# Hybrid block of differential and forgetting attention with gated branches

A Trainium2 kernel in Tile, and a series of changes to it. Each change is traced through the code, then its result is given.

The kernel normalises x, transposes it into the split high and low tiles `hT`, and projects the values into DRAM scratch and the forget gates into `fg`. Eight attention units follow, four differential and four with forget sums: TensorE forms scores and products, VectorE, ScalarE and GpSimd do the softmax and the splits, and the next unit's projections are placed between row groups as fill tasks. The gates of all column blocks but the first and the output projection then run as seven-product block multiplications in `wino`, with branch products merged into `mg` between them. Most matmul operands are kept as a rounded part plus a remainder, so that three or four products stand for one. Pools with tags and a fixed number of buffers hold all tiles; a tile keeps its slot until its last access, and the framework derives all semaphores from the accesses.

## The inputs

The reference program's inputs, by name, type and shape:

~~~text
x: float32 [1, 1024, 1024]
g_pre: float32 [1, 1024]
w_in: float32 [1, 1024, 6152]
b_forget: float32 [1, 8]
lambda_q1: float32 [1, 64]
lambda_k1: float32 [1, 64]
lambda_q2: float32 [1, 64]
lambda_k2: float32 [1, 64]
g_subln: float32 [1, 128]
w_branch: float32 [1, 2, 512, 1024]
w_out: float32 [1, 1024, 1024]
g_post: float32 [1, 1024]
~~~

## The kernel

This version passes the check below.

~~~python
import math
from contextlib import ExitStack
import concourse.bass as bass
import concourse.tile as tile
from concourse import mybir
from concourse.masks import make_identity
from concourse._compat import with_exitstack
F32 = mybir.dt.float32
F32R = mybir.dt.float32r
BF16 = mybir.dt.bfloat16
AF = mybir.ActivationFunctionType
ALU = mybir.AluOpType
PSUM = bass.MemoryType.PSUM
DRAM = bass.MemoryType.DRAM
P = 128
S = 1024
D = 1024
KT = D // P
NB = S // P
CH = 512
NEG = -1.0e30
SKEW = 1
RAWG = ()
YORD = ((), ((0, 0),), ((0, 1), (1, 0)), ((1, 1), (2, 0)), ((2, 1), (4, 0), (4, 1)),
        ((3, 0), (5, 0), (5, 1)), ((3, 1), (6, 0), (6, 1), (7, 0), (7, 1)), ())
ZFILL = ((0,), (1,), (2,), (3,), (4,), (), (5,), (6, 7))
BIG = 3.0e38
EPS = 1e-6
SUB_EPS = 1e-5
LAM_INIT = 0.8 - 0.6 * math.exp(-0.3 * 0)
QA, KA_, VA, ZA, QB, KB_, VB, ZB, GT = 0, 512, 1024, 1544, 2056, 2568, 3080, 3592, 4104
def f32(ap):
    return ap.bitcast(F32)
@with_exitstack
def tile_hybrid_block(
    ctx: ExitStack,
    tc: tile.TileContext,
    x: bass.AP,
    g_pre: bass.AP,
    w_in: bass.AP,
    b_forget: bass.AP,
    lq1: bass.AP,
    lk1: bass.AP,
    lq2: bass.AP,
    lk2: bass.AP,
    g_subln: bass.AP,
    w_branch: bass.AP,
    w_out: bass.AP,
    g_post: bass.AP,
    cos_t: bass.AP,
    sin_t: bass.AP,
    out: bass.AP,
):
    nc = tc.nc
    x2 = x[0]
    w = w_in[0]
    wb = w_branch[0]
    wo = w_out[0]
    out2 = out[0]
    const = ctx.enter_context(tc.tile_pool(name="const", bufs=1))
    small = ctx.enter_context(tc.tile_pool(name="small", bufs=4))
    dram = ctx.enter_context(tc.tile_pool(name="dram", bufs=1, space=DRAM))
    hpool = ctx.enter_context(tc.tile_pool(name="hpool", bufs=1))
    wpool = ctx.enter_context(tc.tile_pool(name="wpool", bufs=2))
    ident = const.tile([P, P], F32, name="ident")
    make_identity(nc, ident)
    identb = const.tile([P, P], BF16, name="identb")
    nc.vector.tensor_copy(identb, ident)
    maskb = const.tile([P, P], BF16, name="maskb")
    nc.gpsimd.memset(maskb, NEG)
    nc.gpsimd.affine_select(
        out=maskb, in_=maskb, pattern=[[1, P]], base=0, channel_multiplier=-1,
        compare_op=ALU.is_gt, fill=0.0,
    )
    mhalf = const.tile([P, 1], F32, name="mhalf")
    nc.gpsimd.memset(mhalf, -0.5)
    bf_bc = const.tile([P, 8], F32, name="bf_bc")
    gsub = const.tile([P, 1], F32, name="gsub")
    nlam = const.tile([P, 1], F32, name="nlam")
    fg = const.tile([P, NB, 8], F32, name="fg")
    hT = [[[hpool.tile([P, 4, CH], F32R, tag=f"h{part}{kh}{sh}", name=f"hT{part}{kh}{sh}")
            for sh in range(2)] for kh in range(2)] for part in range(2)]
    vb_d = dram.tile([S, 4, 256], F32, name="vb_d")
    va_d = dram.tile([S, 4, 256], F32, name="va_d")
    cum_d = dram.tile([8, S], F32, name="cum_d")
    y_d = [dram.tile([P, S], F32, name=f"y_d{t}") for t in range(8)]
    g_d = [[dram.tile([P, S], F32, name=f"g_d{d}_{b}") for b in range(2)] for d in range(KT)]
    z_d = [dram.tile([P, S], F32, name=f"z_d{t}") for t in range(8)]
    def rstd_of(dst, ss, n, eps):
        nc.gpsimd.tensor_scalar(dst, ss, 1.0 / n, eps, op0=ALU.mult, op1=ALU.add)
        nc.gpsimd.tensor_tensor(dst, dst, mhalf, op=ALU.pow)
    bigs = ExitStack()
    big = bigs.enter_context(tc.tile_pool(name="big", bufs=3))
    with ExitStack() as st:
        vw = st.enter_context(tc.tile_pool(name="vw", bufs=1))
        xp = st.enter_context(tc.tile_pool(name="xp", bufs=2))
        tps = st.enter_context(tc.tile_pool(name="tps", bufs=2, space=PSUM))
        pv1 = st.enter_context(tc.tile_pool(name="pv1", bufs=2, space=PSUM))
        g_row = vw.tile([1, D], F32, name="g_row")
        nc.sync.dma_start(g_row, g_pre[0:1])
        one1 = vw.tile([1, P], F32, name="one1")
        nc.gpsimd.memset(one1, 1.0)
        g_bc = vw.tile([P, D], F32, name="g_bc")
        for half in range(2):
            hs = slice(half * CH, (half + 1) * CH)
            tp = tps.tile([P, CH], F32, tag="tp", name=f"gbc{half}")
            nc.tensor.matmul(tp, lhsT=one1, rhs=g_row[:, hs], start=True, stop=True)
            nc.scalar.copy(g_bc[:, hs], tp)
        wv_hi = [None] * KT
        wv_lo = [None] * KT
        def load_wv(k):
            raw = xp.tile([P, 1032], F32, tag="wvraw", name=f"wvraw{k}", bufs=3)
            nc.sync.dma_start(raw[:, 0:512], w[k * P:(k + 1) * P, VB:VB + 512])
            nc.sync.dma_start(raw[:, 512:1032], w[k * P:(k + 1) * P, VA:VA + 520])
            wv_hi[k] = vw.tile([P, 1032], F32R, name=f"wvhi{k}")
            wv_lo[k] = vw.tile([P, 1032], F32R, name=f"wvlo{k}")
            for a, b in ((0, 512), (512, 1032)):
                nc.gpsimd.tensor_scalar(
                    wv_hi[k][:, a:b], raw[:, a:b], 1.0, 1.0, op0=ALU.mult, op1=ALU.mult)
                nc.vector.tensor_tensor(
                    wv_lo[k][:, a:b], raw[:, a:b], wv_hi[k][:, a:b], op=ALU.subtract)
        def x_block(i):
            xs = wpool.tile([P, D], F32, tag="wraw", name=f"xs{i}")
            nc.sync.dma_start(xs, x2[i * P:(i + 1) * P, :])
            xg = xp.tile([P, D], F32, tag="xg", name=f"xg{i}", bufs=2)
            ss = small.tile([P, 1], F32, tag="ss", name=f"ss{i}")
            nc.scalar.activation(xg, xs, AF.Square, accum_out=ss)
            rs = small.tile([P, 1], F32, tag="rs", name=f"rs{i}")
            rstd_of(rs, ss, D, EPS)
            for half in range(2):
                hs = slice(half * CH, (half + 1) * CH)
                nc.vector.scalar_tensor_tensor(
                    xg[:, hs], xs[:, hs], rs, g_bc[:, hs], op0=ALU.mult, op1=ALU.mult)
                tp = tps.tile([P, CH], F32, tag="tp", name=f"xt{i}_{half}")
                for q in range(4):
                    k = half * 4 + q
                    nc.tensor.transpose(tp[:, q * P:(q + 1) * P], xg[:, k * P:(k + 1) * P], ident)
                sl = slice(i % 4 * P, (i % 4 + 1) * P)
                tv = tp.rearrange("p (k s) -> p k s", k=4)
                hh, hl = (hT[part][half][i // 4][:, :, sl] for part in range(2))
                nc.scalar.copy(hh, tv)
                nc.vector.tensor_tensor(hl, tv, hh, op=ALU.subtract)
        def v_block(i):
            sl = slice(i * P, (i + 1) * P)
            hs = slice(i % 4 * P, (i % 4 + 1) * P)
            chunks = ((0, 512), (512, 768), (768, 1032))
            ps = [
                pv1.tile([P, CH], F32, tag=f"v{n}", name=f"pv{i}_{n}")[:, 0:b - a]
                for n, (a, b) in enumerate(chunks)
            ]
            for n, (a, b) in enumerate(chunks):
                first = True
                for k in range(KT):
                    for hp, wt in ((0, wv_hi), (0, wv_lo), (1, wv_hi)):
                        nc.tensor.matmul(
                            ps[n], lhsT=hT[hp][k // 4][i // 4][:, k % 4, hs], rhs=wt[k][:, a:b],
                            start=first, stop=(k == KT - 1 and hp == 1))
                        first = False
            sb = wpool.tile([P, 4, 256], F32R, tag="whi", name=f"vbs{i}")
            p0 = ps[0].rearrange("p (h c) -> p h c", h=4)
            nc.scalar.copy(sb[:, :, 0:128], p0)
            nc.vector.tensor_tensor(sb[:, :, 128:256], p0, sb[:, :, 0:128], op=ALU.subtract)
            nc.sync.dma_start(vb_d[sl], f32(sb))
            sa = wpool.tile([P, 8, 128], F32R, tag="wlo", name=f"vas{i}")
            for n, hh in ((1, 0), (2, 4)):
                pa = ps[n][:, 0:256].rearrange("p (h c) -> p h c", h=4)
                nc.scalar.copy(sa[:, hh:hh + 4, 0:64], pa)
                nc.vector.tensor_tensor(
                    sa[:, hh:hh + 4, 64:128], pa, sa[:, hh:hh + 4, 0:64], op=ALU.subtract)
            nc.vector.tensor_tensor(fg[:, i, :], ps[2][:, 256:264], bf_bc, op=ALU.add)
            nc.sync.dma_start(va_d[sl].rearrange("s a (b c) -> s (a b) c", b=2), f32(sa))
        x_block(0)
        for k in range(KT):
            load_wv(k)
            if k in (2, 5):
                x_block(1 if k == 2 else 2)
        nc.sync.dma_start(bf_bc, b_forget[0:1].to_broadcast([P, 8]))
        for i in range(NB):
            if i + 3 < NB:
                x_block(i + 3)
            v_block(i)
    def load_w(name, src, hi_act=False, lo_pool=False, pieces=None):
        raw = wpool.tile([P, KT, P], F32, tag="wraw", name=f"raw_{name}")
        for ks, piece in pieces or [(slice(0, KT), src)]:
            nc.sync.dma_start(raw[:, ks], piece)
        hi = wpool.tile([P, KT, P], F32R, tag="whi", name=f"hi_{name}")
        lo = wpool.tile([P, KT, P], F32R, tag="wlo", name=f"lo_{name}")
        if hi_act:
            nc.scalar.copy(hi, raw)
        else:
            nc.gpsimd.tensor_scalar(hi, raw, 1.0, 1.0, op0=ALU.mult, op1=ALU.mult)
        eng = nc.gpsimd if lo_pool else nc.vector
        eng.tensor_tensor(lo, raw, hi, op=ALU.subtract)
        return hi, lo
    def w_cols(c0):
        return w[:, c0:c0 + P].rearrange("(k p) n -> p k n", p=P)
    def project(ps, wt, c):
        hi, lo = wt
        for k in range(KT):
            for a, h in ((hi, 0), (hi, 1), (lo, 0)):
                nc.tensor.matmul(
                    ps, lhsT=a[:, k, :], rhs=hT[h][k // 4][c][:, k % 4, :],
                    start=(k == 0 and a is hi and h == 0), stop=(k == KT - 1 and a is lo))
    with ExitStack() as st:
        qk = st.enter_context(tc.tile_pool(name="qk", bufs=2))
        pp = st.enter_context(tc.tile_pool(name="pp", bufs=5))
        ptp = st.enter_context(tc.tile_pool(name="ptp", bufs=3))
        stg = st.enter_context(tc.tile_pool(name="stg", bufs=2))
        pj = st.enter_context(tc.tile_pool(name="pj", bufs=2, space=PSUM))
        sps = st.enter_context(tc.tile_pool(name="sps", bufs=3, space=PSUM))
        tps = st.enter_context(tc.tile_pool(name="tps2", bufs=2, space=PSUM))
        yps = st.enter_context(tc.tile_pool(name="yps", bufs=1, space=PSUM))
        nc.sync.dma_start(gsub, g_subln.rearrange("o p -> p o"))
        nc.gpsimd.tensor_scalar(gsub, gsub, 1.0 - LAM_INIT, 1.0, op0=ALU.mult, op1=ALU.mult)
        cosT = big.tile([P, S], F32, tag="big", name="cosT")
        nc.sync.dma_start(cosT, cos_t)
        sinT = big.tile([P, S], F32, tag="big", name="sinT")
        nc.sync.dma_start(sinT, sin_t)
        dmask = big.tile([P, S], F32, tag="big", name="dmask")
        nc.gpsimd.memset(dmask, 0.0)
        nc.gpsimd.affine_select(
            out=dmask[:, S - P:S], in_=dmask[:, S - P:S], pattern=[[-1, P]], base=0,
            channel_multiplier=1, compare_op=ALU.is_ge, fill=NEG,
        )
        def unit_proj(u):
            diff = u < 4
            t = u if diff else u - 4
            qc, kc = (QB, KB_) if diff else (QA, KA_)
            T = {}
            for n in ("TA", "TB", "KA", "KB", "KC"):
                T[n] = qk.tile([P, S], F32R, tag=n, name=f"{n}{u}")
            def rope(ps, c, nm):
                sl = slice(c * CH, (c + 1) * CH)
                raw = stg.tile([P, CH], F32, tag="raw", name=f"raw{nm}", bufs=3)
                nc.scalar.copy(raw, ps)
                sw = stg.tile([P, CH], F32, tag="sw", name=f"sw{nm}")
                for b in range(4):
                    o = b ^ 1
                    nc.sync.dma_start(sw[b * 32:(b + 1) * 32, :], raw[o * 32:(o + 1) * 32, :])
                nc.vector.tensor_tensor(raw, raw, cosT[:, sl], op=ALU.mult)
                nc.gpsimd.tensor_tensor(sw, sw, sinT[:, sl], op=ALU.mult)
                nc.vector.tensor_tensor(raw, raw, sw, op=ALU.add)
                return raw
            def q_chunk(wt, c):
                sl = slice(c * CH, (c + 1) * CH)
                ps = pj.tile([P, CH], F32, tag="pj", name=f"pq{u}_{c}")
                project(ps, wt, c)
                src = rope(ps, c, f"q{u}_{c}") if diff else ps
                TA, TB = T["TA"], T["TB"]
                nc.scalar.copy(TA[0:64, sl], src[0:64])
                nc.vector.tensor_tensor(TA[64:128, sl], src[0:64], TA[0:64, sl], op=ALU.subtract)
                nc.scalar.copy(TB[64:128, sl], src[64:128])
                nc.vector.tensor_tensor(TB[0:64, sl], src[64:128], TB[64:128, sl], op=ALU.subtract)
            def k_chunk(wt, c):
                sl = slice(c * CH, (c + 1) * CH)
                ps = pj.tile([P, CH], F32, tag="pj", name=f"pk{u}_{c}")
                project(ps, wt, c)
                src = rope(ps, c, f"k{u}_{c}") if diff else ps
                A, B, C = T["KA"], T["KB"], T["KC"]
                nc.scalar.copy(A[0:64, sl], src[0:64])
                nc.scalar.copy(B[64:128, sl], src[64:128])
                nc.vector.tensor_tensor(C[0:64, sl], src[0:64], A[0:64, sl], op=ALU.subtract)
                nc.vector.tensor_tensor(C[64:128, sl], src[64:128], B[64:128, sl], op=ALU.subtract)
                nc.sync.dma_start(f32(A[64:128, sl]), f32(A[0:64, sl]))
                nc.sync.dma_start(f32(B[0:64, sl]), f32(B[64:128, sl]))
            box = {}
            def mk(kind, c, c0):
                def run():
                    if kind not in box:
                        box[kind] = load_w(f"{kind}{u}", w_cols(c0))
                    (q_chunk if kind == "q" else k_chunk)(box[kind], c)
                return run
            tasks = [mk("k", 0, kc + t * P), mk("q", 0, qc + t * P),
                     mk("k", 1, kc + t * P), mk("q", 1, qc + t * P)]
            return T, tasks
        def z_tasks(t):
            return spill_tasks(f"z{t}", (ZA + t * P) if t < 4 else (ZB + (t - 4) * P), z_d[t])
        def spill_tasks(nm, c0, dst):
            box = {}
            def mk(c):
                def run():
                    if not box:
                        box[0] = load_w(nm, w_cols(c0))
                    ps = pj.tile([P, CH], F32, tag="pj", name=f"p{nm}_{c}")
                    project(ps, box[0], c)
                    zs = stg.tile([P, CH], F32, tag="raw", name=f"s{nm}_{c}", bufs=3)
                    nc.scalar.copy(zs, ps)
                    nc.sync.dma_start(dst[:, c * CH:(c + 1) * CH], zs)
                return run
            return [mk(0), mk(1)]
        def pieces(i):
            n = (i + 1) * P
            if n <= CH:
                return [(0, n)]
            if n == 5 * P:
                return [(0, 3 * P), (3 * P, n)]
            return [(0, CH), (CH, n)]
        def s_row(T, m, i, bias, boff, pe_mask, nm):
            A, B = (T["TA"], T["KA"]) if m == 0 else (T["TB"], T["KB"])
            rows = slice(0, 64) if m == 0 else slice(64, 128)
            C = T["KC"]
            n = (i + 1) * P
            qs = slice(i * P, (i + 1) * P)
            pr = pp.tile([P, S], F32, tag="P", name=f"P{nm}_{m}_{i}")
            mx = small.tile([P, 2], F32, tag="mx", name=f"mx{nm}_{m}_{i}", bufs=8)
            pcs = pieces(i)
            for j, (a, b) in enumerate(pcs):
                ps = sps.tile([P, CH], F32, tag="S", name=f"S{nm}_{m}_{i}_{j}")[:, 0:b - a]
                last = j == len(pcs) - 1
                nc.tensor.matmul(ps, lhsT=A[:, qs], rhs=B[:, a:b], start=True, stop=False)
                nc.tensor.matmul(ps, lhsT=A[rows, qs], rhs=C[rows, a:b], start=False,
                                 stop=not (last and pe_mask))
                if last and pe_mask:
                    nc.tensor.matmul(ps[:, b - a - P:b - a], lhsT=identb, rhs=maskb,
                                     start=False, stop=True)
                nc.vector.tensor_tensor_reduce(
                    out=pr[:, a:b], in0=ps, in1=bias[:, boff + a:boff + b], scale=-0.125,
                    scalar=BIG if j == 0 else mx[:, j - 1:j], op0=ALU.add, op1=ALU.min,
                    accum_out=mx[:, j:j + 1])
            le = small.tile([P, 1], F32, tag="l", name=f"l{nm}_{m}_{i}", bufs=8)
            nc.scalar.activation(pr[:, 0:n], pr[:, 0:n], AF.Exp,
                                 bias=mx[:, len(pcs) - 1:len(pcs)], scale=-1.0, accum_out=le)
            nc.vector.reciprocal(le, le)
            return pr, le
        def av(rows, g, vt, hoff, fox, evac, nm):
            yp = yps.tile([P, 2 * P], F32, tag="y", name=f"yp{nm}")
            parts = {}
            def trans(jj):
                pt = tps.tile([P, CH], F32, tag="tp", name=f"pt{nm}_{jj}")
                ph = ptp.tile([P, CH], F32R, tag="ph", name=f"ph{nm}_{jj}")
                pl = ptp.tile([P, CH], F32R, tag="pl", name=f"pl{nm}_{jj}")
                blocks = [(2 * jj, 0), (2 * jj, 1), (2 * jj + 1, 0), (2 * jj + 1, 1)]
                if jj == g:
                    del blocks[2]
                for o, (j, r) in enumerate(blocks):
                    nc.tensor.transpose(
                        pt[:, o * P:(o + 1) * P], rows[2 * g + r][:, j * P:(j + 1) * P], ident)
                n = len(blocks) * P
                nc.scalar.copy(ph[:, 0:n], pt[:, 0:n])
                nc.vector.tensor_tensor(pl[:, 0:n], pt[:, 0:n], ph[:, 0:n], op=ALU.subtract)
                parts[jj] = ph, pl
            def prod(jj):
                ph, pl = parts[jj]
                for j in (2 * jj, 2 * jj + 1):
                    if fox:
                        v = vt[:, j, hoff:hoff + P]
                        prods = ((v, ph), (v, pl))
                    else:
                        v = vt[:, j, 0:P]
                        prods = ((v, ph), (vt[:, j, P:2 * P], ph), (v, pl))
                    odd = j % 2
                    if not odd:
                        o, src = yp, slice(0, 2 * P)
                    elif jj == g:
                        o, src = yp[:, P:2 * P], slice(2 * P, 3 * P)
                    else:
                        o, src = yp, slice(2 * P, 4 * P)
                    for n, (a, b) in enumerate(prods):
                        nc.tensor.matmul(
                            o, lhsT=a, rhs=b[:, src], start=(j == 0 and n == 0),
                            stop=(odd == 1 and jj == g and n == len(prods) - 1))
            for jj in range(g + 1 + SKEW):
                if jj <= g:
                    trans(jj)
                if jj >= SKEW:
                    prod(jj - SKEW)
            evac(yp)
        def unit_attn(u, T):
            diff = u < 4
            t = u if diff else u - 4
            vt = qk.tile([P, NB, 256], F32R, tag="V", name=f"V{u}")
            src = (vb_d if diff else va_d)[:, t, :].rearrange("(b p) c -> p b c", p=P)
            cb = []
            groups = []
            def load():
                nc.sync.dma_start(f32(vt), src)
                if not diff:
                    for m in range(2):
                        b = big.tile([P, S], F32, tag="big", name=f"cb{u}_{m}")
                        h = 2 * t + m
                        nc.sync.dma_start(b, cum_d[h:h + 1, :].to_broadcast([P, S]))
                        cb.append(b)
            if diff:
                def row(i, rows):
                    boff = S - (i + 1) * P
                    p1, l1 = s_row(T, 0, i, dmask, boff, False, f"d{u}")
                    p2, l2 = s_row(T, 1, i, dmask, boff, False, f"d{u}")
                    n = (i + 1) * P
                    nc.vector.tensor_tensor(l2, l2, nlam, op=ALU.mult)
                    nc.gpsimd.tensor_scalar(
                        p2[:, 0:n], p2[:, 0:n], l2, 1.0, op0=ALU.mult, op1=ALU.mult)
                    nc.vector.scalar_tensor_tensor(
                        p1[:, 0:n], p1[:, 0:n], l1, p2[:, 0:n], op0=ALU.mult, op1=ALU.add)
                    rows[i] = p1
                def evac(g):
                    def run(yp):
                        ys = stg.tile([P, 2 * P], F32, tag="ys", name=f"ys{u}_{g}")
                        nc.scalar.copy(ys, yp)
                        nc.sync.dma_start(y_d[u][:, g * 2 * P:(g + 1) * 2 * P], ys)
                    return run
                for g in range(NB // 2):
                    rows = {}
                    groups.append((
                        4 * g + 3,
                        [lambda i=i, rows=rows: row(i, rows) for i in (2 * g, 2 * g + 1)],
                        lambda g=g, rows=rows: av(rows, g, vt, 0, False, evac(g), f"d{u}_{g}")))
            else:
                ysb = {}
                def row(m, i, rows):
                    p1, l1 = s_row(T, m, i, cb[m], 0, True, f"f{u}")
                    n = (i + 1) * P
                    nc.gpsimd.tensor_scalar(
                        p1[:, 0:n], p1[:, 0:n], l1, 1.0, op0=ALU.mult, op1=ALU.mult)
                    rows[i] = p1
                def evac(m, g):
                    def run(yp):
                        if m == 0:
                            ysb[g] = stg.tile([P, 2 * P], F32, tag="ys", name=f"ys{u}_{g}")
                        tmp = stg.tile([P, 2 * P], F32, tag="yt", name=f"yt{u}_{m}_{g}", bufs=1)
                        nc.scalar.copy(tmp[64:128], yp[64:128])
                        nc.vector.tensor_tensor(
                            ysb[g][64 * m:64 * m + 64], yp[0:64], tmp[64:128], op=ALU.add)
                        if m == 1:
                            nc.sync.dma_start(y_d[u][:, g * 2 * P:(g + 1) * 2 * P], ysb[g])
                    return run
                for g in range(NB // 2):
                    for m in range(2):
                        rows = {}
                        groups.append((
                            4 * g + 3,
                            [lambda m=m, i=i, rows=rows: row(m, i, rows) for i in (2 * g, 2 * g + 1)],
                            lambda m=m, g=g, rows=rows: av(
                                rows, g, vt, m * P, True, evac(m, g), f"f{u}_{m}_{g}")))
            return load, groups
        lt = pp.tile([P, 4, 64], F32, tag="P", name="lt")
        for n, v in enumerate((lq1, lk1, lq2, lk2)):
            nc.sync.dma_start(lt[:, n, :], v[0:1].to_broadcast([P, 64]))
        le = small.tile([P, 2], F32, tag="le", name="le", bufs=1)
        for n in range(2):
            nc.vector.tensor_tensor(
                lt[:, 2 * n, :], lt[:, 2 * n, :], lt[:, 2 * n + 1, :], op=ALU.mult)
            nc.vector.tensor_reduce(
                out=le[:, n:n + 1], in_=lt[:, 2 * n, :], axis=mybir.AxisListType.X, op=ALU.add)
        nc.scalar.activation(le, le, AF.Exp)
        nc.vector.tensor_tensor(nlam, le[:, 1:2], le[:, 0:1], op=ALU.subtract)
        nc.vector.tensor_scalar(nlam, nlam, -LAM_INIT, None, op0=ALU.add)
        def forget_sums():
            fgf = fg.rearrange("p a b -> p (a b)")
            fs = pp.tile([P, 4, 64], F32, tag="P", name="fs")
            fn, fe, fu, fc = (fs[:, n, :] for n in range(4))
            nc.vector.tensor_scalar(fn, fgf, -1.0, None, op0=ALU.mult)
            nc.vector.tensor_tensor(fn, fn, fgf, op=ALU.min)
            nc.scalar.activation(fe, fn, AF.Exp)
            nc.vector.tensor_scalar(fu, fe, 1.0, None, op0=ALU.add)
            nc.vector.tensor_scalar(fc, fu, -1.0, None, op0=ALU.add)
            nc.vector.tensor_tensor(fc, fe, fc, op=ALU.subtract)
            nc.scalar.activation(fn, fu, AF.Ln)
            nc.vector.reciprocal(fu, fu)
            nc.vector.tensor_tensor(fc, fc, fu, op=ALU.mult)
            nc.vector.tensor_tensor(fn, fn, fc, op=ALU.add)
            nc.vector.tensor_scalar(fe, fgf, 0.0, None, op0=ALU.min)
            nc.vector.tensor_tensor(fe, fe, fn, op=ALU.subtract)
            lf = pp.tile([8, S], F32, tag="P", name="lf")
            cum = pp.tile([8, S], F32, tag="P", name="cum")
            ones8 = pp.tile([8, S], F32, tag="P", name="ones8")
            nc.gpsimd.memset(ones8, 1.0)
            for half in range(2):
                tp = tps.tile([P, CH], F32, tag="tp", name=f"ft{half}")
                for q in range(4):
                        b = half * 4 + q
                        nc.tensor.transpose(tp[0:8, q * P:(q + 1) * P], fe[:, b * 8:(b + 1) * 8], ident)
                nc.scalar.copy(lf[:, half * CH:(half + 1) * CH], tp[0:8, :])
            nc.vector.tensor_tensor_scan(cum, ones8, lf, initial=0.0, op0=ALU.mult, op1=ALU.add)
            nc.vector.tensor_scalar(cum, cum, -8.0, None, op0=ALU.mult)
            nc.sync.dma_start(cum_d, cum)
        T, tasks = unit_proj(0)
        for tk in tasks:
            tk()
        pend = None
        for u in range(8):
            load, groups = unit_attn(u, T)
            if u == 1:
                forget_sums()
            load()
            fill = []
            if u + 1 < 8:
                T, tasks = unit_proj(u + 1)
                fill += tasks
            for t in ZFILL[u]:
                fill += z_tasks(t)
            total = sum(s[0] for s in groups)
            done, nf = 0, 0
            for n, (wgt, rws, prd) in enumerate(groups):
                for r in rws:
                    r()
                if pend:
                    pend()
                pend = prd
                done += wgt
                while nf < len(fill) and nf < len(fill) * done / total:
                    fill[nf]()
                    nf += 1
        pend()
    bigs.close()
    gw = ExitStack()
    wx = gw.enter_context(tc.tile_pool(name="wx", bufs=2))
    tmp = gw.enter_context(tc.tile_pool(name="tmp", bufs=8))
    ydp = gw.enter_context(tc.tile_pool(name="ydp", bufs=1))
    xst = ExitStack()
    xps = xst.enter_context(tc.tile_pool(name="xps", bufs=8, space=PSUM))
    onesr = wx.tile([P, P], F32R, tag="onesr", name="onesr", bufs=1)
    nc.gpsimd.tensor_scalar(onesr, ident, 0.0, 1.0, op0=ALU.mult, op1=ALU.add)
    epsb = wx.tile([P, 1], F32, tag="epsb", name="epsb", bufs=1)
    nc.gpsimd.memset(epsb, SUB_EPS)
    def split(dst, src, eng=nc.vector):
        hi, lo = dst[:, 0], dst[:, 1]
        nc.scalar.copy(hi, src)
        eng.tensor_tensor(lo, src, hi, op=ALU.subtract)
    opn = [0]
    def left_operands(nm, a11, a12, a21, a22):
        comb = {}
        def combine(name, x, y, op):
            if name not in comb:
                comb[name] = wx.tile([P, 4, P], F32, tag="comb", name=f"{name}_{nm}", bufs=4)
                nc.gpsimd.tensor_tensor(comb[name], x, y, op=op)
            return comb[name]
        def s1():
            return combine("S1", a21, a22, ALU.add)
        def s2():
            return combine("S2", s1(), a11, ALU.subtract)
        def get(m):
            v = {1: lambda: a11, 2: lambda: a12, 4: lambda: a22, 5: s1, 6: s2,
                 3: lambda: combine("S4", a12, s2(), ALU.subtract),
                 7: lambda: combine("S3", a11, a21, ALU.subtract)}[m]()
            pool, tag = ((wpool, "whi"), (wpool, "wlo"), (wx, "wop"))[opn[0] % 3]
            opn[0] += 1
            t = pool.tile([P, 2, 4, P], F32R, tag=tag, name=f"a{m}_{nm}")
            split(t, v, nc.gpsimd if m in (2, 4) else nc.vector)
            return t
        return get
    def wino(nm, left, right, order, out11, out12, out21, out22):
        x, c = {}, {}
        def new(key):
            c[key] = tmp.tile([P, CH], F32, tag="t", name=f"c{key}_{nm}")
            return c[key]
        def add(dst, a, b):
            nc.vector.tensor_tensor(dst, a, b, op=ALU.add)
        for m in order:
            a = left(m)
            x[m] = xps.tile([P, CH], F32, tag="x", name=f"x{m}_{nm}")
            for k in range(4):
                for n, (ai, bi) in enumerate(((0, 0), (0, 1), (1, 0))):
                    nc.tensor.matmul(x[m], lhsT=a[:, ai, k, :], rhs=right[m][bi][k],
                                     start=(k == 0 and n == 0), stop=(k == 3 and n == 2))
            if m == 1:
                nc.scalar.copy(new("11"), x[1])
            if "u2" not in c and "11" in c and 6 in x:
                add(new("u2"), x[6], c["11"])
            if "12" not in c and "u2" in c and 5 in x:
                add(new("12"), x[5], c["u2"])
            if "u3" not in c and "12" in c and 7 in x:
                c["u3"] = c["u2"]
                add(c["u3"], x[7], c["u3"])
                add(new("22"), x[5], c["u3"])
                out22(c["22"])
            if 2 in x and "u2" in c and out11:
                add(c["11"], x[2], c["11"])
                out11(c["11"])
                out11 = None
            if 3 in x and "12" in c and out12:
                add(c["12"], x[3], c["12"])
                out12(c["12"])
                out12 = None
            if 4 in x and "22" in c and out21:
                add(c["u3"], x[4], c["u3"])
                out21(c["u3"])
                out21 = None
            yield
        assert not (out11 or out12 or out21)
    def run_all(*gens):
        for _ in zip(*gens):
            pass
    tst = ExitStack()
    tpool = tst.enter_context(tc.tile_pool(name="tpool", bufs=1))
    yz = {}
    def y_load(t):
        g = t // 2
        if t % 2 == 0:
            if t < 4:
                yz[g] = ydp.tile([P, 2, S], F32, tag=f"yd{g}", name=f"yd{g}")
            else:
                yz[g] = hpool.tile([P, 2, S], F32, tag=f"h{g - 2}01", name=f"yf{g}")
        nc.sync.dma_start(yz[g][:, t % 2, :], y_d[t])
    def y_work(t, c):
        ys = yz[t // 2][:, t % 2, c * CH:(c + 1) * CH]
        zs = tmp.tile([P, CH], F32, tag="t", name=f"zs{t}_{c}")
        nc.sync.dma_start(zs, z_d[(t + 4) % 8][:, c * CH:(c + 1) * CH])
        if t < 4:
            sq = tmp.tile([P, CH], F32, tag="t", name=f"sq{t}_{c}")
            nc.scalar.activation(sq, ys, AF.Square)
            sh, sl = (tmp.tile([P, CH], F32R, tag="ox", name=f"sq{part}{t}_{c}", bufs=2)
                      for part in range(2))
            nc.scalar.copy(sh, sq)
            nc.gpsimd.tensor_tensor(sl, sq, sh, op=ALU.subtract)
            ps = xps.tile([P, CH], F32, tag="x", name=f"ssq{t}_{c}")
            nc.tensor.matmul(ps, lhsT=onesr, rhs=sh, start=True, stop=False)
            nc.tensor.matmul(ps, lhsT=onesr, rhs=sl, start=False, stop=True)
            nc.scalar.activation(sq, ps, AF.Sqrt, bias=epsb, scale=1.0 / P)
            nc.vector.reciprocal(sq, sq)
            nc.vector.scalar_tensor_tensor(ys, ys, gsub, sq, op0=ALU.mult, op1=ALU.mult)
        nc.gpsimd.tensor_tensor(ys, ys, zs, op=ALU.mult)
        nc.scalar.activation(zs, zs, AF.Sigmoid)
        nc.vector.tensor_tensor(ys, ys, zs, op=ALU.mult)
    def gate_out(d, br, c, g, src):
        nc.scalar.activation(g, src, AF.Sigmoid)
        nc.sync.dma_start(g_d[d][br][:, c * CH:(c + 1) * CH], g)
    def gates_plain(d):
        for br in range(2):
            wt = load_w(f"g{br}_{d}", w_cols(GT + br * D + d * P), True, True)
            for c in range(2):
                ps = xps.tile([P, CH], F32, tag="x", name=f"pg{d}_{br}_{c}")
                project(ps, wt, c)
                gate_out(d, br, c, tmp.tile([P, CH], F32, tag="t", name=f"g{d}_{br}_{c}"), ps)
    hB = {1: (0, 0), 2: (1, 0), 3: (1, 1)}
    h_ops = {m: [[hT[part][kh][sh][:, k, :] for k in range(4)] for part in range(2)]
             for m, (kh, sh) in hB.items()}
    def h_combinations():
        for m in (5, 6, 7, 4):
            ts = [tpool.tile([P, 4, CH], F32R, tag=f"T{m}{part}", name=f"T{m}{part}")
                  for part in range(2)]
            h_ops[m] = [[t[:, k, :] for k in range(4)] for t in ts]
        for k in range(4):
            def full(kh, sh):
                t = tmp.tile([P, CH], F32, tag="t", name=f"f{kh}{sh}_{k}")
                nc.gpsimd.tensor_tensor(t, hT[0][kh][sh][:, k, :], hT[1][kh][sh][:, k, :], op=ALU.add)
                return t
            def parts(m, t):
                hi, lo = h_ops[m][0][k], h_ops[m][1][k]
                nc.scalar.copy(hi, t)
                nc.vector.tensor_tensor(lo, t, hi, op=ALU.subtract)
            f12, f11, f22, f21 = full(0, 1), full(0, 0), full(1, 1), full(1, 0)
            nc.vector.tensor_tensor(f11, f12, f11, op=ALU.subtract)
            parts(5, f11)
            nc.vector.tensor_tensor(f11, f22, f11, op=ALU.subtract)
            parts(6, f11)
            nc.vector.tensor_tensor(f12, f22, f12, op=ALU.subtract)
            parts(7, f12)
            nc.vector.tensor_tensor(f21, f21, f11, op=ALU.subtract)
            parts(4, f21)
    def gates_pair(d, order):
        raw = []
        for br in range(2):
            r = wpool.tile([P, KT, P], F32, tag="wraw", name=f"raw{d}_{br}")
            nc.sync.dma_start(r, w_cols(GT + br * D + d * P))
            raw.append(r)
        left = left_operands(f"g{d}", raw[0][:, 0:4], raw[0][:, 4:8], raw[1][:, 0:4], raw[1][:, 4:8])
        run_all(wino(f"g{d}", left, h_ops, order,
                     *(lambda t, br=br, c=c: gate_out(d, br, c, t, t)
                       for br in range(2) for c in range(2))))
    ORD = (1, 6, 5, 7, 2, 3, 4)
    h_combinations()
    gates_plain(0)
    for t in range(4):
        y_load(t)
    for d in range(1, KT):
        if d == 4:
            for t in range(4, 8):
                y_load(t)
        gates_pair(d, ORD if d < KT - 1 else (7, 5, 6, 4, 1, 2, 3))
        for t, c in YORD[d]:
            y_work(t, c)
    tst.close()
    mpool = gw.enter_context(tc.tile_pool(name="mpool", bufs=1))
    mg = mpool.tile([P, KT, S], F32, name="mg")
    hslot = {(kh, sh): [(hpool, f"h{part}{kh}{sh}") for part in range(2)]
             for kh in range(2) for sh in range(2)}
    eslot = [(mpool, f"e{n}") for n in range(4)]
    def slot(s, shape, dtype, name):
        return s[0].tile(shape, dtype, tag=s[1], name=name)
    yT = {}
    for g, ss in ((2, eslot[0:2]), (3, eslot[2:4]), (0, hslot[0, 0]), (1, hslot[1, 0])):
        yT[g] = [slot(ss[part], [P, 2, S], F32R, f"yT{part}_{g}") for part in range(2)]
        for j in range(2):
            nc.scalar.copy(yT[g][0][:, j], yz[g][:, j])
            nc.vector.tensor_tensor(yT[g][1][:, j], yz[g][:, j], yT[g][0][:, j], op=ALU.subtract)
    def branch(d, br, wt, c):
        ps = xps.tile([P, CH], F32, tag="x", name=f"pb{d}_{br}_{c}")
        sl = slice(c * CH, (c + 1) * CH)
        hi, lo = wt
        for k in range(4):
            g = k // 2 + (2 if br == 0 else 0)
            kk = d % 2 * 4 + k
            for a, h in ((hi, 0), (hi, 1), (lo, 0)):
                nc.tensor.matmul(
                    ps, lhsT=a[:, kk, :], rhs=yT[g][h][:, k % 2, sl],
                    start=(k == 0 and a is hi and h == 0), stop=(k == 3 and a is lo))
        return ps
    def merge(d, br, c, ps):
        sl = slice(c * CH, (c + 1) * CH)
        m = mg[:, d, sl]
        if br == 0:
            g = m
        else:
            g = tmp.tile([P, CH], F32, tag="t", name=f"gb{d}_{c}")
        nc.sync.dma_start(g, g_d[d][br][:, sl])
        if (d, br) in RAWG:
            nc.scalar.activation(g, g, AF.Sigmoid)
        nc.vector.tensor_tensor(g, ps, g, op=ALU.mult)
        if br == 1:
            nc.gpsimd.tensor_tensor(m, m, g, op=ALU.add)
    for br in range(2):
        for d in range(KT):
            if d % 2 == 0:
                wbr = load_w(f"br{br}_{d}", None, True, True, [
                    (slice(4 * n, 4 * n + 4),
                     wb[br][:, (d + n) * P:(d + n + 1) * P].rearrange("(k p) n -> p k n", p=P))
                    for n in range(2)])
            for c in range(2):
                merge(d, br, c, branch(d, br, wbr, c))
    r_slots = {(1, 1): (ydp, "yd0"), (1, 2): (ydp, "yd1"), (2, 2): hslot[0, 1][0], (2, 1): hslot[0, 1][1]}
    r = {}
    for kh, eh in r_slots:
        r[kh, eh] = slot(r_slots[kh, eh], [P, 4, CH], F32, f"wo{kh}{eh}")
        nc.sync.dma_start(
            r[kh, eh],
            wo[(kh - 1) * CH:kh * CH, (eh - 1) * CH:eh * CH].rearrange("(k p) e -> p k e", p=P))
    wo_ops = {}
    def wo_parts(m, src, slots):
        ts = [slot(ss, [P, 4, CH], F32R, f"wo_op{m}{part}") for part, ss in enumerate(slots)]
        for j in range(2):
            js = slice(2 * j, 2 * j + 2)
            nc.scalar.copy(ts[0][:, js], src[:, js])
            nc.vector.tensor_tensor(ts[1][:, js], src[:, js], ts[0][:, js], op=ALU.subtract)
        wo_ops[m] = [[t[:, k, :] for k in range(4)] for t in ts]
    def wo_sub(dst, a, b):
        for j in range(2):
            js = slice(2 * j, 2 * j + 2)
            nc.gpsimd.tensor_tensor(dst[:, js], a[:, js], b[:, js], op=ALU.subtract)
    wo_parts(1, r[1, 1], hslot[1, 1])
    wo_sub(r[1, 1], r[1, 2], r[1, 1])
    wo_sub(r[1, 2], r[2, 2], r[1, 2])
    wo_parts(7, r[1, 2], eslot[0:2])
    wo_parts(5, r[1, 1], eslot[2:4])
    wo_sub(r[1, 1], r[2, 2], r[1, 1])
    wo_parts(6, r[1, 1], hslot[0, 0])
    wo_sub(r[1, 1], r[2, 1], r[1, 1])
    wo_parts(4, r[1, 1], hslot[1, 0])
    wo_parts(2, r[2, 1], [r_slots[1, 2], r_slots[1, 1]])
    hi3 = slot(r_slots[2, 1], [P, 4, CH], F32R, "wo_op30")
    lo3 = [wpool.tile([P, 2, CH], F32R, tag="wraw", name=f"wo_op31{j}") for j in range(2)]
    for j in range(2):
        js = slice(2 * j, 2 * j + 2)
        nc.scalar.copy(hi3[:, js], r[2, 2][:, js])
        nc.vector.tensor_tensor(lo3[j], r[2, 2][:, js], hi3[:, js], op=ALU.subtract)
    wo_ops[3] = [[hi3[:, k, :] for k in range(4)], [lo3[k // 2][:, k % 2, :] for k in range(4)]]
    gx = slot(r_slots[2, 2], [P, 2, D], F32, "gx")
    gp_bc = gx[:, 0]
    nc.sync.dma_start(gp_bc, g_post[0:1].to_broadcast([P, D]))
    last = NB - 1
    lx = []
    def out_half(i, e, o, st):
        es = slice(e * CH, (e + 1) * CH)
        if i in (3, last):
            if not lx:
                lx.append(slot(hslot[1, 1][0], [P, 4, CH], F32, "lx"))
            xs = lx[0][:, (0 if i == 3 else 2) + e]
        else:
            xs = tmp.tile([P, CH], F32, tag="ox", name=f"ox{i}_{e}", bufs=2)
        nc.sync.dma_start(xs, x2[i * P:(i + 1) * P, es])
        ss = small.tile([P, 1], F32, tag="oss", name=f"oss{i}_{e}")
        nc.scalar.activation(gx[:, 1, 0:CH], o, AF.Square, accum_out=ss)
        (nc.vector if i == last else nc.gpsimd).tensor_tensor(o, o, gp_bc[:, es], op=ALU.mult)
        st.append((e, o, xs, ss))
        if len(st) == 2:
            rs = small.tile([P, 1], F32, tag="ors", name=f"ors{i}")
            nc.gpsimd.tensor_tensor(rs, ss, st[0][3], op=ALU.add)
            rstd_of(rs, rs, D, EPS)
            for e, o, xs, _ in st:
                es = slice(e * CH, (e + 1) * CH)
                nc.vector.scalar_tensor_tensor(o, o, rs, xs, op0=ALU.mult, op1=ALU.add)
                nc.sync.dma_start(out2[i * P:(i + 1) * P, es], o)
    def out_pair(i, order):
        st = ([], [])
        def out(n, e):
            return lambda t: out_half(i + 4 * n, e, t, st[n])
        def blk(n, kh):
            return mg[:, 4 * kh:4 * kh + 4, (i + 4 * n) * P:(i + 4 * n + 1) * P]
        left = left_operands(f"o{i}", blk(0, 0), blk(0, 1), blk(1, 0), blk(1, 1))
        return wino(f"o{i}", left, wo_ops, order, out(0, 0), out(0, 1), out(1, 0), out(1, 1))
    opn[0] = 2
    OORD = (1, 7, 6, 5, 4, 2, 3)
    run_all(out_pair(0, OORD), out_pair(1, OORD))
    run_all(out_pair(2, ORD))
    run_all(out_pair(3, ORD))
    xst.close()
    gw.close()
_INS = ["x", "g_pre", "w_in", "b_forget", "lambda_q1", "lambda_k1", "lambda_q2", "lambda_k2",
        "g_subln", "w_branch", "w_out", "g_post"]
_OUTS = [((1, 1024, 1024), "float32")]
def _rope_tables():
    import numpy as np
    pos = np.arange(S, dtype=np.float32)
    inv = (10000.0 ** (-np.arange(0, 64, 2, dtype=np.float32) / np.float32(64)).astype(np.float64)).astype(np.float32)
    ang = (pos[:, None] * inv[None, :]).astype(np.float64)
    c = np.cos(ang).astype(np.float32).T
    s = np.sin(ang).astype(np.float32).T
    return np.ascontiguousarray(np.concatenate([c, c, c, c])), np.ascontiguousarray(np.concatenate([-s, s, -s, s]))
def kernel(**inputs):
    import numpy as _np
    import concourse.bacc as _bacc
    import concourse.tile as _tile
    from concourse import mybir as _mybir
    from concourse.bass_utils import run_bass_kernel_spmd as _run
    nc = _bacc.Bacc("TRN2", target_bir_lowering=False, num_devices=1)
    arrays, args = {}, []
    for name in _INS:
        a = _np.ascontiguousarray(inputs[name])
        arrays[f"in_{name}_dram"] = a
        args.append(nc.dram_tensor(f"in_{name}_dram", a.shape, _mybir.dt.from_np(a.dtype), kind="ExternalInput").ap())
    for name, a in zip(("cos", "sin"), _rope_tables()):
        arrays[f"in_{name}_dram"] = a
        args.append(nc.dram_tensor(f"in_{name}_dram", a.shape, _mybir.dt.from_np(a.dtype), kind="ExternalInput").ap())
    for i, (shape, dtype) in enumerate(_OUTS):
        dt = _mybir.dt.from_np(_np.dtype(dtype))
        args.append(nc.dram_tensor(f"out_{i}_dram", shape, dt, kind="ExternalOutput").ap())
    with _tile.TileContext(nc, schedule_with_timeline_sim=True) as tc:
        tile_hybrid_block(tc, *args)
    r = _run(nc, [arrays], core_ids=[0])
    return r.results[0]["out_0_dram"]
~~~

## The check

Each version is built for the chip and then run in the instruction-level simulator with its race detector on. The run must end, and the outputs must be finite and agree with the reference within bounds. A version can fail by a data race (a PSUM bank conflict among them), a semaphore race, a deadlock, NaN or inf, wrong values, a read of memory that it has not written, or a refusal by the build. The simulator fills memory that was never written with NaN and refuses most reads of bytes that still belong to an earlier tile. Tile gives a tile its slot at its first write; tiles of one tag take their slots in the order in which the code first writes them, while other ready work may be reordered; a deadlock over slots is found when the kernel is built.

## Change 1, to the kernel above

~~~diff
--- before.py
+++ after.py
@@ -598,13 +598,11 @@
         if t < 4:
             sq = tmp.tile([P, CH], F32, tag="t", name=f"sq{t}_{c}")
             nc.scalar.activation(sq, ys, AF.Square)
-            sh, sl = (tmp.tile([P, CH], F32R, tag="ox", name=f"sq{part}{t}_{c}", bufs=2)
-                      for part in range(2))
-            nc.scalar.copy(sh, sq)
-            nc.gpsimd.tensor_tensor(sl, sq, sh, op=ALU.subtract)
+            sr = wx.tile([P, 2, CH], F32R, tag="wop", name=f"sr{t}_{c}")
+            split(sr, sq)
             ps = xps.tile([P, CH], F32, tag="x", name=f"ssq{t}_{c}")
-            nc.tensor.matmul(ps, lhsT=onesr, rhs=sh, start=True, stop=False)
-            nc.tensor.matmul(ps, lhsT=onesr, rhs=sl, start=False, stop=True)
+            for part in range(2):
+                nc.tensor.matmul(ps, lhsT=onesr, rhs=sr[:, part], start=(part == 0), stop=(part == 1))
             nc.scalar.activation(sq, ps, AF.Sqrt, bias=epsb, scale=1.0 / P)
             nc.vector.reciprocal(sq, sq)
             nc.vector.scalar_tensor_tensor(ys, ys, gsub, sq, op0=ALU.mult, op1=ALU.mult)
~~~

The squared values in y_work are split into one two-part tile sr of wx's tag wop, by split, in place of two tmp tiles of tag ox. Two things are to be checked: whether each wop slot sr takes can be freed by the left operands of wino that share the tag, and whether the two matmuls into ps read both parts of sr with start set only on the first.

`sr` has shape `[P, 2, CH]` in F32R, which is 2 × 512 × 4 = 4096 bytes per partition, and a left operand of tag `wop` is `[P, 2, 4, P]`, also 4096 bytes, so the tag's two slots keep their size. Four instructions touch an `sr`: the copy and the subtraction in `split`, and the two matmuls with `onesr`. All are issued from `y_work`, which runs when `gates_pair` has returned. A left operand is touched by its own `split` and by the twelve matmuls issued between `a = left(m)` and `yield`. Every access to one `wop` tile therefore stands before the first write of the next, so a slot waits only for earlier work and no circle can close.

`split(sr, sq)` writes the rounded copy to `sr[:, 0]` and the remainder to `sr[:, 1]`. The loop visits both parts, with start set at part 0 and stop at part 1. The second matmul adds to the first, and `ps` holds the full sum of `sq` over partitions before Sqrt overwrites `sq`.

Verdict: it passes the check.

Result: the version passed the check.

## Change 2, to the kernel above

~~~diff
--- before.py
+++ after.py
@@ -689,7 +689,7 @@
         hi, lo = wt
         for k in range(4):
             g = k // 2 + (2 if br == 0 else 0)
-            kk = d % 2 * 4 + k
+            kk = br * 4 + k
             for a, h in ((hi, 0), (hi, 1), (lo, 0)):
                 nc.tensor.matmul(
                     ps, lhsT=a[:, kk, :], rhs=yT[g][h][:, k % 2, sl],
~~~

The index kk, which picks the slices of the weight tile that branch multiplies, is computed from br in place of the parity of d. Two things are to be checked: whether kk selects the four slices of wbr that load_w filled for column block d, and whether each selected slice is paired with the yT group of the same branch and rows.

`load_w` for a branch runs only where `d % 2 == 0`, and fills `slice(4 * n, 4 * n + 4)` from columns `(d + n) * P`. Slices 0 to 3 of `wbr` therefore hold the even column block and slices 4 to 7 the odd one, both from `wb[br]`. The new `kk = br * 4 + k` runs over 0 to 3 for br 0 and over 4 to 7 for br 1, whatever d is. At odd d, br 0 multiplies the weights of block d − 1; at even d, br 1 multiplies those of block d + 1. Eight of the sixteen (d, br) pairs take a neighbour's columns.

Within either half, slice offset k holds rows k × 128 of `wb[br]`. `g` is 2 or 3 for br 0 and 0 or 1 for br 1, and `yT[g][h][:, k % 2, sl]` is the y tile of the same rows, so this pairing holds.

All slices read are written, so the values are finite. `merge` multiplies each product by `g_d[d][br]` and puts it in `mg[:, d, sl]`, so each of the eight blocks of `mg` carries one wrong term into the output projection.

Verdict: it gives wrong values.

Result: the version gave wrong values.

~~~text
output 0 (1, 1024, 1024): relative error 7.111e-01 (under 2e-2 is asked for); farthest at (0, 107, 103): -4.661904335021973 for 0.41237640380859375
~~~

## Change 3, to the kernel above

~~~diff
--- before.py
+++ after.py
@@ -20,7 +20,6 @@
 CH = 512
 NEG = -1.0e30
 SKEW = 1
-RAWG = ()
 YORD = ((), ((0, 0),), ((0, 1), (1, 0)), ((1, 1), (2, 0)), ((2, 1), (4, 0), (4, 1)),
         ((3, 0), (5, 0), (5, 1)), ((3, 1), (6, 0), (6, 1), (7, 0), (7, 1)), ())
 ZFILL = ((0,), (1,), (2,), (3,), (4,), (), (5,), (6, 7))
@@ -699,22 +698,16 @@
         sl = slice(c * CH, (c + 1) * CH)
         m = mg[:, d, sl]
         if br == 0:
-            g = m
+            nc.sync.dma_start(m, g_d[d][0][:, sl])
+            nc.vector.tensor_tensor(m, ps, m, op=ALU.mult)
         else:
             g = tmp.tile([P, CH], F32, tag="t", name=f"gb{d}_{c}")
-        nc.sync.dma_start(g, g_d[d][br][:, sl])
-        if (d, br) in RAWG:
-            nc.scalar.activation(g, g, AF.Sigmoid)
-        nc.vector.tensor_tensor(g, ps, g, op=ALU.mult)
-        if br == 1:
+            nc.sync.dma_start(g, g_d[d][1][:, sl])
+            nc.vector.tensor_tensor(g, ps, g, op=ALU.mult)
             nc.gpsimd.tensor_tensor(m, m, g, op=ALU.add)
-    for br in range(2):
-        for d in range(KT):
-            if d % 2 == 0:
-                wbr = load_w(f"br{br}_{d}", None, True, True, [
-                    (slice(4 * n, 4 * n + 4),
-                     wb[br][:, (d + n) * P:(d + n + 1) * P].rearrange("(k p) n -> p k n", p=P))
-                    for n in range(2)])
+    for d in range(KT):
+        wbr = load_w(f"br{d}", wb[:, :, d * P:(d + 1) * P].rearrange("a (k p) n -> p (a k) n", p=P), True, True)
+        for br in range(2):
             for c in range(2):
                 merge(d, br, c, branch(d, br, wbr, c))
     r_slots = {(1, 1): (ydp, "yd0"), (1, 2): (ydp, "yd1"), (2, 2): hslot[0, 1][0], (2, 1): hslot[0, 1][1]}
~~~

The merge loops run with d outside and br inside, one load_w per d fetches both branches' weights, and merge is rewritten without RAWG. Two things are to be checked: whether each m in mg holds the br 0 product before the br 1 product is added, and whether kk in branch selects the slices of wbr that hold branch br of column block d.

For each d the loop runs br 0 for both c and then br 1. At br 0, `merge` loads gate 0 into `m` by DMA and multiplies it by `ps` in place; at br 1 it forms the second product in `g`, and gpsimd adds that to `m`. The DMA, the first product and the addition touch the same bytes of `mg`, so their order follows the code. `RAWG` was empty, so its test was never true. Each `m` holds the br 0 product before the addition.

The new `load_w` source is rearranged to `p (a k) n`, with a the branch and k the row block. Slices 0 to 3 of `wbr` hold branch 0 of column block d, and slices 4 to 7 hold branch 1. `branch` still has `kk = d % 2 * 4 + k`, which picks the half by the parity of d. At even d both values of br multiply branch 0's weights, and at odd d both multiply branch 1's.

So br 1 at even d pairs `yT` groups 0 and 1 with branch 0's weights, and br 0 at odd d pairs groups 2 and 3 with branch 1's. Eight of sixteen products are wrong but finite, and every block of `mg` contains one.

Verdict: it gives wrong values.

Result: the version gave wrong values.

~~~text
output 0 (1, 1024, 1024): relative error 7.094e-01 (under 2e-2 is asked for); farthest at (0, 27, 360): -3.973198890686035 for 1.4838640689849854
~~~

## Change 4, to the kernel above

~~~diff
--- before.py
+++ after.py
@@ -203,7 +203,7 @@
                     start=(k == 0 and a is hi and h == 0), stop=(k == KT - 1 and a is lo))
     with ExitStack() as st:
         qk = st.enter_context(tc.tile_pool(name="qk", bufs=2))
-        pp = st.enter_context(tc.tile_pool(name="pp", bufs=5))
+        pp = st.enter_context(tc.tile_pool(name="pp", bufs=8))
         ptp = st.enter_context(tc.tile_pool(name="ptp", bufs=3))
         stg = st.enter_context(tc.tile_pool(name="stg", bufs=2))
         pj = st.enter_context(tc.tile_pool(name="pj", bufs=2, space=PSUM))
~~~

The pool pp, which holds the P tiles of the attention rows, gets eight buffers per tag in place of five. Two things are to be checked: whether pp fits in a partition's usable SBUF beside hpool, wpool, big, qk, ptp and stg, and whether each P tile keeps its slot until the transposes in av have read it.

The pools open during attention stack up in one partition. `hpool` has eight tags of 4 × 512 × 4 bytes, 64 KiB. `wpool` has three tags of 4 KiB in two buffers, 24 KiB, and `big` has 12 KiB. `qk` holds five 4 KiB tags and the 8 KiB `V`, twice: 56 KiB. `pp` has one tag `P` of 4 KiB, now eight times: 32 KiB. `ptp` has two 2 KiB tags in three buffers, 12 KiB. These make 200 KiB, and `const` with `small` adds about 2.4 KiB.

The Trainium skill (SBUF — State Buffer) gives 224 − 16 = 208 KiB usable per partition, so less than 6 KiB remains when `stg` is placed. `stg` needs 6 KiB for `raw`, 4 for `sw`, 2 for `ys` and 1 for `yt`, 13 KiB in all. It does not fit, and the build stops there.

A P tile holds its slot until its last reader, which for `p1` is a transpose in `av`. Extra slots take nothing from that, so the second place would hold; the layout of the pools fails first.

Verdict: the build refuses it.

Result: the version was refused by the build.

~~~text
ValueError: Not enough space for pool "stg" with 13 kb per partition, max_allocated=0 in MemoryType.SB. There was 5.4375 kb per partition left
  Pool allocated at kernel.py:208
  line 827, in kernel: tile_hybrid_block(tc, *args)
~~~

## Change 5, to the kernel above

~~~diff
--- before.py
+++ after.py
@@ -203,7 +203,7 @@
                     start=(k == 0 and a is hi and h == 0), stop=(k == KT - 1 and a is lo))
     with ExitStack() as st:
         qk = st.enter_context(tc.tile_pool(name="qk", bufs=2))
-        pp = st.enter_context(tc.tile_pool(name="pp", bufs=5))
+        pp = st.enter_context(tc.tile_pool(name="pp", bufs=6))
         ptp = st.enter_context(tc.tile_pool(name="ptp", bufs=3))
         stg = st.enter_context(tc.tile_pool(name="stg", bufs=2))
         pj = st.enter_context(tc.tile_pool(name="pj", bufs=2, space=PSUM))
~~~

The pool pp, which holds the P tiles of the attention rows, gets six buffers per tag in place of five. Two things are to be checked: whether each P tile keeps its slot until the transposes in av have read it, and whether the pools open during attention, with pp at six buffers, fit in a partition's usable SBUF.

A P tile keeps its slot until its last access, and `pend` makes the transposes of one group come after the rows of the next. When a differential group starts, two `p1` tiles of the earlier group are held. Its first row adds `p1` and `p2`, and `p2` is last read by that row's `scalar_tensor_tensor`; its second row adds two more. The peak is 2 + 1 + 2 = 5. A forgetting group peaks at 2 + 2 = 4. `forget_sums` adds to two held tiles first `fs`, `ones8` and `lf`, then `cum` once `fs` has been transposed, again 5. Six slots cover each case, so the earliest unfinished instruction always finds one.

In bytes, `pp` takes 6 × 4 = 24 KiB. `hpool` 64, `wpool` 24, `big` 12, `qk` 56, `pp` 24, `ptp` 12 and `stg` 13 sum to 205 KiB. `const` and `small` hold two identities, a mask, `fg` and short columns, about 2.4 KiB even with each column rounded up to 32 bytes. The total of about 207.4 KiB lies under the 208 KiB that remain of 224 after the 16 KiB descriptor scratch.

Verdict: it passes the check.

Result: the version passed the check.
